# A change to a kernel

A Trainium2 kernel in raw Bass. Each change is traced through the code before it is run; then its result is given, and at the end why.

## The inputs

From the reference program:

~~~python
D_MODEL = 1024
BATCH = 1
SEQ = 1024
DEPTH = 1
DEC_BATCH = 8
DEC_SEQ = 8
PAST_LEN = 1024
PAGE_SIZE = 128
N_HEADS = 8
QK_NOPE = 64
QK_ROPE = 32
V_HEAD = 64
Q_RANK = 384
KV_RANK = 256
MLA_WIDTH = N_HEADS * V_HEAD
QK_SCALE = (QK_NOPE + QK_ROPE) ** -0.5
ROPE_BASE = 10000.0
Q_BLOCK = 128
N_GROUPS = 8
GROUP_DIM = 64
GMLP_WIDTH = N_GROUPS * GROUP_DIM
CHUNK = 128
OFF_KV = Q_RANK
OFF_KR = OFF_KV + KV_RANK
OFF_G = OFF_KR + QK_ROPE
IN_COLS = OFF_G + 2 * GMLP_WIDTH
MIX_WIDTH = MLA_WIDTH + GMLP_WIDTH
D_FF = -(-8 * D_MODEL // (3 * 256)) * 256
EPS = 1e-6
kernel_name = "hymba_mla_gmlp_decoder_step"
_drawn_inputs = setup_inputs
def setup_inputs(seed: int = 0) -> dict:
    key = jax.random.key(seed)
    ks = iter(jax.random.split(key, 32))
    f32 = jnp.float32
    def nrm(shape, scale):
        return jax.random.normal(next(ks), shape, f32) * scale
    def gain(shape):
        return 1.0 + 0.05 * jax.random.normal(next(ks), shape, f32)
    n_pages = PAST_LEN // PAGE_SIZE
    n_used = DEC_BATCH * n_pages
    n_pool = n_used + (n_used + 3) // 4
    page_table = jax.random.permutation(next(ks), n_pool)[:n_used].reshape(DEC_BATCH, n_pages).astype(jnp.int32)
    return {
        "x_prompt": nrm((BATCH, SEQ, D_MODEL), 1.0),
        "x_sample": nrm((DEC_BATCH, DEC_SEQ, D_MODEL), 1.0),
        "cache_ckv": nrm((DEPTH, n_pool, PAGE_SIZE, KV_RANK), 1.0),
        "cache_krope": nrm((DEPTH, n_pool, PAGE_SIZE, QK_ROPE), 1.0),
        "page_table": page_table,
        "norm1_g": gain((DEPTH, D_MODEL)),
        "w_in": nrm((DEPTH, D_MODEL, IN_COLS), D_MODEL ** -0.5),
        "q_norm_g": gain((DEPTH, Q_RANK)),
        "w_q_up": nrm((DEPTH, Q_RANK, N_HEADS * (QK_NOPE + QK_ROPE)), Q_RANK ** -0.5),
        "kv_norm_g": gain((DEPTH, KV_RANK)),
        "w_uk": nrm((DEPTH, KV_RANK, N_HEADS, QK_NOPE), KV_RANK ** -0.5),
        "w_uv": nrm((DEPTH, KV_RANK, N_HEADS, V_HEAD), KV_RANK ** -0.5),
        "v_norm_g": gain((DEPTH, GMLP_WIDTH)),
        "v_norm_b": nrm((DEPTH, GMLP_WIDTH), 0.02),
        "w_spatial": nrm((DEPTH, N_GROUPS, CHUNK, CHUNK), CHUNK ** -0.5),
        "b_spatial": 1.0 + nrm((DEPTH, N_GROUPS, CHUNK), 0.1),
        "out_norm_mla_g": gain((DEPTH, MLA_WIDTH)),
        "out_norm_gmlp_g": gain((DEPTH, GMLP_WIDTH)),
        "w_out": nrm((DEPTH, MIX_WIDTH, D_MODEL), MIX_WIDTH ** -0.5),
        "norm2_g": gain((DEPTH, D_MODEL)),
        "w_gate": nrm((DEPTH, D_MODEL, D_FF), D_MODEL ** -0.5),
        "w_up": nrm((DEPTH, D_MODEL, D_FF), D_MODEL ** -0.5),
        "w_down": nrm((DEPTH, D_FF, D_MODEL), D_FF ** -0.5),
        "final_norm_g": gain((D_MODEL,)),
    }
def setup_inputs(seed=0):
    import zlib
    import numpy as np
    out = dict(_drawn_inputs(seed))
    spreads = {}
    factors = {'v_norm_b': 2.873}
    for name, (base, spread) in spreads.items():
        noise = np.random.default_rng([zlib.crc32(name.encode()), seed]).standard_normal(out[name].shape)
        drawn = base * np.exp(spread * noise) if base else spread * noise
        out[name] = __import__('jax').numpy.asarray(drawn.astype(out[name].dtype))
    for name, factor in factors.items():
        out[name] = (out[name] * factor).astype(out[name].dtype)
    return out
~~~

## The kernel

This version passes the check below. Parts that the changes do not touch are left out, as marked.

~~~python
from contextlib import ExitStack
import concourse.bass as bass
from concourse import mybir
F32 = mybir.dt.float32
F32R = mybir.dt.float32r
I32 = mybir.dt.int32
ALU = mybir.AluOpType
ACT = mybir.ActivationFunctionType
AX = mybir.AxisListType
P = 128
D = 1024
SEQ = 1024
# ... lines 13 to 15 left out
KD = D // P
H = 8
NOPE, ROPE, VH = 64, 32, 64
# ... lines 19 to 53 left out
TURNS = NF // 2
HALF, SUB = T // 2, T // 4
KH = KD // 2
ROWS_OUT = [*range(KH, KD), *range(KH)]
OUT_STEPS = [(i, 2 * (i // KD) + c) for i in range(2 * KD - 2) for c in range(2)]
OUT_STEPS += [(i, c) for c in (2, 3) for i in (2 * KD - 2, 2 * KD - 1)]
ADDED_1, ADDED_2 = KD - 2, 2 * KD - 5
PROD = 7
SUMS = 14
GATE_UP = ((0, 2, 4), (1, 3, 6))
M2, M6, M4, M1, M3, M5, M7 = range(7)
A_TERMS = {M2: ((2, 1), (3, 1)), M6: ((2, 1), (0, -1)), M4: ((3, 1),), M1: ((0, 1), (3, 1)),
           M3: ((0, 1),), M5: ((0, 1), (1, 1)), M7: ((1, 1), (3, -1))}
# ... lines 67 to 75 stand in the diff
PASSES = PROD + 1
COLUMNS = ((HALF, HALF), (0, SUB), (SUB, SUB))
def rows(t):
    return P if t < NT - 1 else NS
def offsets(n):
    return [*range(0, n - P + 1, P)] + ([n - P] if n % P else [])
def tr_count(u):
    return 12 * (u // 2) + 4 * (u % 2)
# ... lines 84 to 92 left out
def build(nc, d):
    ctx = ExitStack()
    with ctx:
# ... lines 96 to 220 left out
        bufP, bufC = reg.put("bufP", [P, 2, HALF]), reg.put("bufC", [P, 2, HALF])
        bufD = Region(C0).put("bufD", [P, 2, HALF])
        reg = Region(B0, C0)
        ab = [reg.put(f"ab{b}", [P, TURNS, HALF]) for b in range(2)]
        reg = Region(A0, B0)
        ab += [reg.put(f"ab{b}", [P, TURNS, HALF]) for b in (2, 3)]
        bHL = [reg.put(f"bHL{r}", [P, 2, HALF], F32R) for r in range(RING)]
        bsum = reg.put("bsum", [P, 2, HALF])
        araw = Region(B0 + 3 * 16 * HALF * 2, C0).put("araw", [P, RING, 2, 512])
        aHL = [Region(S0 + 4096 * r).put(f"aHL{r}", [P, 2, 512], F32R) for r in range(2)]
        aHL += [Region(V0 + 8192 + 4096 * r).put(f"aHL{2 + r}", [P, 2, 512], F32R) for r in range(2)]
        part = Region(V0 + 16384, nc.sbuf_usable_end).put("part", [P, KH, HALF])
        a7, b7 = Region(B0).put("a7", [P, TURNS, 512]), ab[1]
        sqh = Region(A0).put("sqh", [P, KD, HALF])
        reg = Region(A0 + 4 * TURNS * HALF, A0 + 8 * TURNS * HALF)
        aHL += [reg.put(f"aHL{r}", [P, 2, 512], F32R) for r in range(4, 7)]
        sqy = reg.put("sqy", [P, KH, HALF])
        aHL[4:4] = [Region(B0 + 3 * 16 * HALF * 2 + 4096 * r).put(f"aHL{7 + r}", [P, 2, 512], F32R) for r in range(RING)]
# ... lines 239 to 246 left out
        def sem(name):
            return ctx.enter_context(nc.semaphore(name))
        ld_norm1, ld_const, ld_cs, ld_uk, ld_uv = (
            sem(n) for n in ("ld_norm1", "ld_const", "ld_cs", "ld_uk", "ld_uv"))
        ld_x = [sem(f"ld_x{c}") for c in range(len(CH1))]
        raw_full = [sem(f"raw_full{s}") for s in range(2)]
        cp_full = [sem(f"cp_full{s}") for s in range(CB)]
        out_v, out_ckv, out_ky = sem("out_v"), sem("out_ckv"), sem("out_ky")
        made, made_r, made_z, sp_masked, split_seen, split_hi, split_lo = (
            sem(n) for n in ("made", "made_r", "made_z", "sp_masked", "split_seen", "split_hi", "split_lo"))
        nm_sq, nm_sum, nm_pick, nm_column, nm_mean, nm_pow, nm_diag, nm_spread = (
            sem("nm_" + n) for n in ("sq", "sum", "pick", "column", "mean", "pow", "diag", "spread"))
        n1_x, n1_hi, n1_lo = (sem("n1_" + n) for n in ("x", "hi", "lo"))
        v_ready, v_gelu, v_b1, v_b2, v_ve, v_rv, v_n1, v_n2, v_fin, v_hi, v_lo = (
            sem("v_" + n) for n in ("ready", "gelu", "b1", "b2", "ve", "rv", "n1", "n2", "fin", "hi", "lo"))
        sp_ready, sp_free = sem("sp_ready"), sem("sp_free")
        u_ready, u_gelu, u_g, u_sq, u_ve, u_rv, u_gn, u_tr, u_out = (
            sem("u_" + n) for n in ("ready", "gelu", "g", "sq", "ve", "rv", "gn", "tr", "out"))
        z_ready, z_free = sem("z_ready"), sem("z_free")
        kr_a, kr_ok, kr_two, kr_hi, kr_lo = (sem("kr_" + n) for n in ("a", "ok", "two", "hi", "lo"))
        n2_x, n2_hi, n2_lo = (sem("n2_" + n) for n in ("x", "hi", "lo"))
        gen_ready, gen_free, gen_hi = sem("gen_ready"), sem("gen_free"), sem("gen_hi")
        q_nope, q_hi, q_lo, q_s = (sem("q_" + n) for n in ("nope", "hi", "lo", "s"))
        vg_ready, vg_hi, vg_free = sem("vg_ready"), sem("vg_hi"), sem("vg_free")
        s_ready, s_nm, s_exp, s_rc, s_pn, s_pd = (
            sem("s_" + n) for n in ("ready", "nm", "exp", "rc", "pn", "pd"))
        t_ready, t_hi, t_free, pv_x, o_free = (sem(n) for n in ("t_ready", "t_hi", "t_free", "pv_x", "o_free"))
        q4_ready, q4_e = sem("q4_ready"), sem("q4_e")
        s4_ready, s4_mk, s4_nm, s4_exp, s4_rc = (
            sem("s4_" + n) for n in ("ready", "mk", "nm", "exp", "rc"))
        t4_ready, t4_a, t4_b, t4_new, pv4, o4_tok, o4_ready, o4, a4, a4_e = (
            sem(n) for n in ("t4_ready", "t4_a", "t4_b", "t4_new", "pv4", "o4_tok", "o4_ready", "o4", "a4", "a4_e"))
        n3_x = sem("n3_x")
        m_hi, m_lo, w_ready, w_free = sem("m_hi"), sem("m_lo"), sem("w_ready"), sem("w_free")
        n4_sq, n4_added, rs_x = sem("n4_sq"), sem("n4_added"), sem("rs_x")
        x2_out = [sem(f"x2_out{j}") for j in range(2)]
        h2_x, t_x, x_hi, x_lo_d = (sem("x_" + n) for n in ("h2", "t", "hi", "lo_d"))
        ff_full = [sem(f"ff_full{r}") for r in range(RING)]
        s_add, cw_hi, cw_lo, prod = sem("s_add"), sem("cw_hi"), sem("cw_lo"), sem("prod")
        kept, added, gated, blocks = sem("kept"), sem("added"), sem("gated"), sem("blocks")
        act_out = [sem(f"act_out{b}") for b in range(4)]
        ab_full = [sem(f"ab_full{b}") for b in range(4)]
        a_sum, b_sum, dn_hi, dn_lo = (sem(n) for n in ("a_sum", "b_sum", "dn_hi", "dn_lo"))
        dn, dn_ev, y_add, y_last = (sem(n) for n in ("dn", "dn_ev", "y_add", "y_last"))
        n5_sq, n5_add, n5_t, n5_x = sem("n5_sq"), sem("n5_add"), sem("n5_t"), sem("n5_x")
        x2s = nc.dram_tensor("x2s", (P, KD, T), F32).ap()
        acts = nc.dram_tensor("acts", (4, TURNS, P, HALF), F32).ap()
        def z_banks(g, j):
            b = 2 * g + (0 if j in (0, 3, 4, 5) else 4)
            return b
        def pair(b):
            return ps[:, b:b + 2, 0:SUB]
# ... lines 299 to 303 left out
        def raw_loads(t):
            return 16 * (TURNS + sum(LOADS[v // TURNS] for v in range(t % RING, t + 1, RING)))
        def a_made(t):
            return TURNS * A_MADE.index(t // TURNS) + t % TURNS + 1
        def block_tile(b, k):
            n = TURNS * (b - 1) + k
            return ab_full[1 + n % 3], 16 * (n // 3 + 1)
        def weights_of(t):
            k = t % TURNS
            return aHL[t % RING] if t < LAST else aHL[(LAST + k) % RING] if k < RING else aHL[k]
        def highs(t, part):
            return 2 * t + 1 + part if t < LATE else LATE + t + 1
        def lows(t):
            return highs(t, 1)
        def wait_act(engine, b, k):
            if b:
                engine.wait_ge(*block_tile(b, k))
            else:
                engine.wait_ge(ab_full[0], 16 if k < TURNS - 1 else 32)
# ... lines 323 to 329 stand in the diff
                s = p - M7
                return b7[:, k, SUB * s:SUB * s + SUB]
            return bsum[:, b_sum_slot(t), :] if len(B_TERMS[p]) == 2 else ab[B_TERMS[p][0][0]][:, k, :]
        def b_sum_slot(t):
            return (sums_to(B_TERMS, t) - 1) % 2
        def b_sum_before(t):
            n = sums_to(B_TERMS, t)
# ... lines 337 to 339 left out
        def adds_to(p):
            return sum(len(TARGETS[v]) for v in range(p))
        def y_block(b):
            i, j = b // 2, b % 2
            return x2[:, KH * i:KH * i + KH, HALF * j:HALF * j + HALF]
# ... lines 345 to 352 left out
        def _(sp_):
# ... lines 354 to 357 left out
            def load_x(c):
                c0, n = CH1[c]
                sp_.dma_start(x1[:, :, c0:c0 + n], d["x"][:, :, c0:c0 + n]).then_inc(ld_x[c], 16)
# ... lines 361 to 392 left out
            def fetch(b, numbers):
                for j, page in enumerate(numbers):
# ... lines 395 to 420 left out
            def load_rows(j):
                sp_.dma_start(x2[:, 2 * j:2 * j + 2, :], d["x"][:, 2 * j:2 * j + 2, :]).then_inc(ld_x[j], 16)
# ... lines 423 to 435 left out
            def gate_up(i, b):
                src = d["w_gu"][bass.ds(4 * i + b, 1), :, :].rearrange("a p n -> (a p) n")
                sp_.dma_start(wraw[:, b, :], src).then_inc(ff_full[b], 16)
# ... lines 439 to 453 left out
            def store_act(i, b, x):
                dst = acts[b, bass.ds(i, 1), :, :].rearrange("a p n -> (a p) n")
                sp_.dma_start(dst, x).then_inc(act_out[b], 16)
            def turn(i, last=False):
                sp_.wait_ge(s_add, 4 * i + 3)
                sp_.wait_ge(cw_lo, PROD * i + 1)
                if last:
                    load_down(0)
                else:
                    gate_up(i + 1, 0)
                sp_.wait_ge(blocks, 4 * i + 1)
# ... lines 465 to 484 stand in the diff
                sp_.wait_ge(blocks, 4 * i + 3)
                store_act(i, 2, bufC[:, 1, :])
                sp_.wait_ge(blocks, 4 * i + 4)
                store_act(i, 1, bufP[:, 1, :])
            def load_ab0(k0, k1):
                if k0 == 0:
                    sp_.wait_ge(prod, 2 * PROD * (TURNS - 1) + 4)
                sp_.wait_ge(act_out[0], 16 * k1)
                sp_.dma_start(ab[0][:, k0:k1, :], acts[0, k0:k1, :, :].rearrange("t p n -> p t n")).then_inc(ab_full[0], 16)
            def load_tile(b, k):
                if b > 1 and k == 0:
                    sp_.wait_ge(prod, 2 * PROD * TURNS)
                sp_.wait_ge(act_out[b], 16 * (TURNS if k == TURNS - 1 else TURNS - 1))
                full, count = block_tile(b, k)
                if count > 16:
                    sp_.wait_ge(full, count - 16)
                sp_.dma_start(ab[b][:, k, :], acts[b, k, :, :]).then_inc(full, 16)
            def load_down(t):
                p, k = t // TURNS, t % TURNS
# ... lines 504 to 517 stand in the diff
                    turn(2 * i + (1 + r))
            turn(TURNS - 2)
            turn(TURNS - 1, last=True)
            rows_back = {2 * j + 1 + (0 if m >= KH else TURNS): m for m in range(KD) for j in (m % KH,)}
            for t in range(RING, LAST):
                sp_.wait_ge(dn_lo, 2 * (t - RING) + 1)
                load_down(t)
                n = t - RING
# ... lines 526 to 529 left out
                if n in rows_back:
# ... lines 531 to 533 left out
                    sp_.dma_start(x2[:, m, :], x2s[:, m, :]).then_inc(ld_x[m // 2], 16)
            for h, (c0, n) in enumerate(COLUMNS):
# ... lines 536 to 542 left out
        def _(pool):
            def split(n, hi, lo, width=1024, turns=0, i=0):
# ... lines 545 to 548 left out
                pool.tensor_scalar(hi, r, 1.0, 0.0, ALU.mult, ALU.add).then_inc(split_hi, 1)
                if lo is not None:
                    pool.wait_ge(split_hi, n + 1 + turns * i)
                    pool.tensor_tensor(lo, r, hi, ALU.subtract).then_inc(split_lo, 1)
# ... lines 553 to 556 left out
            def add_squares(i):
# ... lines 558 to 560 left out
                pool.tensor_tensor(sqa[:, :], sqa[:, :], sqb[:, i % 2, :], ALU.add).then_inc(n4_added, 1)
# ... lines 562 to 582 left out
            for t in range(NT + 1):
# ... lines 584 to 595 left out
                if t >= 2:
                    w = t - 2
                    pool.wait_ge(v_hi, w + 1)
                    pool.tensor_tensor(vL[:, w, :], vf[:, w, :], vH[:, w, :], ALU.subtract).then_inc(v_lo, 1)
# ... lines 600 to 628 left out
            def query_lo(p):
                for hh in range(2):
                    for c, (c0, n) in enumerate(CH):
# ... lines 632 to 634 left out
                        pool.tensor_tensor(qL[:, hh, c0:c0 + n], qt_[:, j % 3, 0:n],
                                           qH[:, hh, c0:c0 + n], ALU.subtract).then_inc(q_lo, 1)
# ... lines 637 to 647 left out
            pool.tensor_tensor(kL[NOPE:P, 1, :], kr[NOPE:P, 0:SEQ], kH[NOPE:P, 1, :],
                               ALU.subtract).then_inc(kr_lo, 1)
# ... lines 650 to 681 left out
            def add_quarter(c):
# ... lines 683 to 685 left out
                pool.tensor_tensor(sqa[:, cols], sqa[:, cols], sqb[:, 0, cols], ALU.add).then_inc(n4_added, 1)
            def weights_low(i, j, par):
                pool.wait_ge(cw_hi, PROD * i + j + 1)
                w = ws[(par + j) % 2]
                pool.tensor_tensor(w[:, 1, :], w_source(j), w[:, 0, :], ALU.subtract).then_inc(cw_lo, 1)
# ... lines 691 to 712 left out
        def _(pe):
# ... lines 714 to 723 left out
            def spread(j, bank, n):
                pe.wait_ge(nm_diag, j + 1)
                for i, o in enumerate(offsets(n)):
# ... lines 727 to 810 left out
            for m in range(KQ + KC + 1):
                pe.wait_ge(split_lo, N_IN + m + 1)
                s = m % 2
                for c, (c0, n) in enumerate(CH):
# ... lines 815 to 945 left out
            def sample_scores(g):
# ... lines 947 to 957 left out
                for r in range(KC):
                    for part in range(2):
                        for i in range(2):
                            b = 2 * g + i
                            nc.tensor.matmul(ps[NS * i:NS * i + NS, bank + part, :].rearrange("p (g n) -> p g n", g=4),
                                             qlat[:, r, NS * b:NS * b + NS],
                                             cp[b % CB][:, 4 * part:4 * part + 4, P * r:P * r + P],
                                             start=r == 0, stop=False)
                for part in range(2):
                    for j in range(BLOCKS):
                        n = slice(ROPE * j, ROPE * j + ROPE)
                        for i in range(2):
                            b = 2 * g + i
                            out = ps[NS * i:NS * i + NS, bank + part, :].rearrange("p (g n) -> p g n", g=4)
                            nc.tensor.matmul(out[:, :, n], qz[j // 2][:, j % 2, b, :],
                                             cp[b % CB][:, 4 * part:4 * part + 4, 2 * KVR:REC],
# ... lines 974 to 1053 left out
            def row_sums(g, bank, sources, at):
                for i, o in enumerate(at):
                    for x, src in enumerate(sources):
# ... lines 1057 to 1059 left out
            for q, (i, c) in enumerate(OUT_STEPS):
# ... lines 1061 to 1072 left out
                for j, k in enumerate(MIXED):
# ... lines 1074 to 1083 left out
                elif q == 2 * KD + 2:
                    pe.wait_ge(nm_diag, J_N4 + 1)
                    for x in range(2):
                        for j, o in enumerate(offsets(SUB)):
# ... lines 1088 to 1165 left out
            def token_sums(h, sources, bank, n, gap):
                for x, src in enumerate(sources):
                    for i, o in enumerate(offsets(n)):
# ... lines 1169 to 1171 left out
            def token_spread(h, banks):
                pe.wait_ge(nm_diag, J_N5 + h + 1)
                n = COLUMNS[h][1]
                for x, b in enumerate(banks):
                    for c in range(0, SUB, P):
                        a, z = SUB * x + c, min(SUB * x + c + P, SUB * x + SUB)
                        while a < z:
                            i = next(i for i, o in enumerate(offsets(n)) if o <= a < o + P)
                            o = offsets(n)[i]
                            e = min(z, o + P)
                            last = nc.tensor.matmul(ps[:, b, a - SUB * x:e - SUB * x], ones[:, :],
                                                    diag5[:, i, a - o:e - o], start=True, stop=True)
                            a = e
                last.then_inc(nm_spread, 1)
# ... lines 1186 to 1192 stand in the diff
                    token_spread(0, (5, 7))
                elif t == LATE + 5:
                    pe.wait_ge(n5_add, 9)
                    token_sums(1, [sqt[:, 0, 0, :]], 0, SUB, 0)
                elif t == LATE + 8:
                    token_spread(1, (2,))
                pe.wait_ge(dn_lo, lows(t))
                w, x = weights_of(t), bHL[t % RING]
                for o in range(KH):
                    if p == M7 + 1 and k == 0:
# ... lines 1203 to 1205 left out
                        pe.wait_ge(dn_ev, KH * (p - 1) + o + 1)
                    elif k == 0:
                        pe.wait_ge(added, SUMS * TURNS + o - 3)
                    at = slice(P * o, P * o + P)
                    for s in range(2) if p < M7 else (p - M7,):
                        cols = slice(SUB * s, SUB * s + SUB) if p < M7 else slice(0, SUB)
                        last = mm3(ps[:, 2 * o + s, 0:SUB], w[:, 0, at], w[:, 1, at], x[:, 0, cols], x[:, 1, cols],
# ... lines 1213 to 1219 stand in the diff
                    if o == 0:
                        pe.wait_ge(y_last, KH + i + 1)
                        nc.tensor.matmul(ps[:, 1 + 2 * i, 500:501], sqy[:, 0, SUB + c:SUB + c + P], ones[:, 0:1],
                                         start=True, stop=False)
                    last = nc.tensor.matmul(ps[:, 1 + 2 * i, 500:501], sqt[:, 1, o, c:c + P], ones[:, 0:1],
                                            start=False, stop=o == KH - 1)
            last.then_inc(nm_sum, 1)
# ... lines 1227 to 1229 left out
        def _(act):
# ... lines 1231 to 1234 left out
            def squares1(c):
                c0, n = CH1[c]
                act.wait_ge(ld_x[c], 16)
# ... lines 1238 to 1318 left out
            for c, (c0, n) in enumerate(CH):
# ... lines 1320 to 1365 left out
            def move_weighed(u):
                p, hh, blk = u // 4, u // 2 % 2, u % 2
                act.wait_ge(pv_x, tr_count(u + 1))
                part = slice(VH * hh, VH * hh + VH)
                hi(aT[part, p, 512 * blk:512 * blk + 512], ps[part, 6 + u % 2, :]).then_inc(o_free, 1)
# ... lines 1371 to 1485 left out
            def weights_high(i, j, par):
# ... lines 1487 to 1490 left out
                if j in (0, 1, 5):
                    b = {0: 0, 1: 1, 5: 3}[j]
                    act.wait_ge(ff_full[b], 16 * i + 16)
# ... lines 1494 to 1513 left out
            def silu(i, x, sums):
                act.wait_ge(added, SUMS * i + sums)
                nc.scalar.activation(x, x, ACT.Silu).then_inc(gated, 1)
# ... lines 1517 to 1536 left out
            silu(0, bufC[:, 0, :], 1)
# ... lines 1538 to 1541 left out
            silu(0, bufD[:, 0, :], 7)
            weights_high(1, 0, 1)
            silu(0, bufC[:, 0, :], 11)
            silu(0, bufP[:, 0, :], 13)
            def down_high(t):
                p, k = t // TURNS, t % TURNS
                if t >= LAST + RING:
                    act.wait_ge(dn_lo, 2 * LAST)
                    act.wait_ge(b_sum, sums_to(B_TERMS, LAST + TURNS - 1))
                elif t >= RING:
                    step_done(act, t - RING)
                elif t < 2:
                    act.wait_ge(cw_lo, PROD * (TURNS - 1) + 4)
                    act.wait_ge(s_add, 4 * TURNS)
                else:
                    act.wait_ge(prod, 2 * PROD * TURNS - 2)
# ... lines 1558 to 1564 stand in the diff
                if t < RING:
                    act.wait_ge(prod, 2 * PROD * TURNS - (0 if t else 2))
                elif t >= LAST + RING:
                    step_done(act, t - RING)
                if p >= M7:
                    act.wait_ge(b_sum, sums_to(B_TERMS, LAST + k))
                    x = act_of(t)
                elif len(B_TERMS[p]) == 2:
                    act.wait_ge(b_sum, sums_to(B_TERMS, t))
                    x = act_of(t)
                else:
                    b = B_TERMS[p][0][0]
                    wait_act(act, b, k)
                    x = ab[b][:, k, :]
                hi(bHL[t % RING][:, 0, 0:SUB if p >= M7 else HALF], x).then_inc(dn_hi, 1)
            def step_done(engine, t):
                p, k = t // TURNS, t % TURNS
                if k == TURNS - 1:
                    engine.wait_ge(dn, sums_done(p, KH - 1))
                else:
                    engine.wait_ge(dn, (TURNS - 1 + KH) * p + k + 1)
            def turn(i, par, last=False):
                weights_high(i, 1, par)
                keep_p1(i, 0)
                weights_high(i, 2, par)
                keep_p1(i, 1)
                silu(i, bufC[:, 0, :], 1)
# ... lines 1592 to 1603 stand in the diff
                for r in range(2):
                    turn(2 * i + (1 + r), 1 - r)
            turn(TURNS - 2, 1)
            turn(TURNS - 1, 0, last=True)
            act_high(1)
            def keep_product(p):
                if p == 0:
                    act.wait_ge(act_out[1], 16 * TURNS)
                    act.wait_ge(act_out[3], 16 * TURNS)
                else:
                    act.wait_ge(y_add, adds_to(p))
                for o in range(KH):
                    act.wait_ge(dn, sums_done(p, o))
                    hi(halves(part[:, o, :]), pair(2 * o)).then_inc(dn_ev, 1)
# ... lines 1618 to 1620 left out
            for t in range(2, STEPS):
                if t < LATE:
                    down_high(t)
                act_high(t)
                if t % TURNS == RING - 2 and TURNS <= t < LATE:
                    keep_product(t // TURNS - 1)
                if t == LAST + 1:
                    act.wait_ge(dn_lo, 2 * LAST)
                    act.wait_ge(b_sum, sums_to(B_TERMS, LAST + TURNS - 1))
                    act.wait_ge(y_add, adds_to(M5))
# ... lines 1631 to 1638 stand in the diff
                    for x in range(2):
                        hi(rs5[:, SUB * x:SUB * x + SUB], ps[:, 5 + 2 * x, 0:SUB]).then_inc(rs_x, 1)
                elif t == LATE + 4:
                    act.wait_ge(y_last, KH)
                    square(sqt[:, 0, :, :], slice(0, KH), slice(0, SUB), n5_sq)
            for o in range(KH):
                act.wait_ge(y_last, KH + o + 1)
                square(sqt[:, 1, o, :], o, slice(SUB, HALF), n5_t)
        @block.vector
        def _(dve):
            def scaled(out, x, gain, factor):
                return nc.vector.scalar_tensor_tensor(out, x, gain, factor, ALU.mult, ALU.mult)
            def columns(j, bank, width, n, picked=diag):
# ... lines 1652 to 1665 left out
                nc.vector.tensor_reduce(sums[:, 0:k], picked[:, 0:k, :], AX.X, ALU.add).then_inc(nm_column, 1)
                dve.wait_ge(nm_column, j + 1)
                nc.vector.tensor_scalar(ms[:, j % 4, 0:k], sums[:, 0:k], 1.0 / width, EPS,
                                        ALU.mult, ALU.add).then_inc(nm_mean, 1)
# ... lines 1670 to 1682 left out
            def norm1(c):
# ... lines 1684 to 1686 left out
                for k in range(KD + 1):
# ... lines 1688 to 1690 left out
                    if k:
                        dve.wait_ge(n1_hi, KD * c + k)
                        nc.vector.tensor_tensor(hL[:, k - 1, c0:c0 + n], x1[:, k - 1, c0:c0 + n],
                                                hH[:, k - 1, c0:c0 + n], ALU.subtract).then_inc(n1_lo, 1)
            def weights_lo(n, lo, hi):
                dve.wait_ge(split_hi, n + 1)
                nc.vector.tensor_tensor(lo, raw[:, n % 2, :], hi, ALU.subtract).then_inc(split_lo, 1)
# ... lines 1698 to 1704 left out
            for t in range(NT + 1):
                if t == 2:
                    norm1(3)
                if t < NT:
# ... lines 1709 to 1714 left out
                    nc.vector.tensor_scalar(ve[0:m, t % 4:t % 4 + 1], mv[0:m, s, 1:2], EPS, None,
                                            ALU.add).then_inc(v_ve, 1)
                if t >= 1:
# ... lines 1718 to 1720 left out
                    nc.vector.tensor_scalar(x, x, mv[0:m, w % 2, 0:1], rv[0:m, w % 4:w % 4 + 1], ALU.subtract,
# ... lines 1722 to 1725 left out
                    nc.vector.tensor_tensor(x, x, vgb[0:m, 1, :], ALU.add).then_inc(v_fin, 1)
# ... lines 1727 to 1729 left out
            for g in range(G):
                dve.wait_ge(sp_ready, g + 1)
                nc.vector.tensor_scalar(mix[:, 0:8, GD * g:GD * g + GD],
                                        ps[:, 4 + g % 4, :].rearrange("p (c n) -> p c n", c=8),
                                        bs[:, g:g + 1], None, ALU.add).then_inc(sp_free, 1)
            dve.wait_ge(sp_ready, G + 1)
            grp = "p (g n) -> p g n"
            nc.vector.tensor_tensor(mix[0:NS, 8, :].rearrange(grp, g=G), ps[0:NS, 4, :].rearrange(grp, g=G),
                                    bs8[:, :].unsqueeze(2).broadcast_to((NS, G, GD)), ALU.add).then_inc(sp_free, 1)
            dve.wait_ge(sp_free, G + 1)
            for t in range(NT + 1):
# ... lines 1741 to 1745 left out
                if t >= 1:
# ... lines 1747 to 1749 left out
                    nc.vector.tensor_scalar(ve[0:m, s], ssq[0:m, s], 1.0 / GW, EPS, ALU.mult,
                                            ALU.add).then_inc(u_ve, 1)
# ... lines 1752 to 1765 left out
            def low2(j):
# ... lines 1767 to 1769 left out
                nc.vector.tensor_tensor(lo[:, :, c0:c0 + n], x[:, :, c0:c0 + n], h[:, :, c0:c0 + n],
                                        ALU.subtract).then_inc(n2_lo, 1)
# ... lines 1772 to 1775 left out
            def rope_key(c):
# ... lines 1777 to 1786 left out
                nc.vector.tensor_tensor(kr[NOPE:QK, cols], kr[NOPE:QK, cols], qr2[NOPE:QK, 0:n],
                                        ALU.add).then_inc(kr_ok, 1)
# ... lines 1789 to 1797 left out
            nc.vector.tensor_tensor(kL[NOPE:P, 0, :], kr[NOPE:P, 0:SEQ], kH[NOPE:P, 0, :],
                                    ALU.subtract).then_inc(kr_lo, 1)
            def move_gen(p, i):
# ... lines 1801 to 1811 left out
                else:
                    c0 = 512 * i
                    for hh in range(2):
                        dve.wait_ge(gen_hi, 4 * p + 2 * i + hh + 1)
                        ins = nc.vector.tensor_tensor(kL[0:NOPE, hh, c0:c0 + 512],
                                                      ps[NOPE * hh:NOPE * hh + NOPE, i % 4, :],
                                                      kH[0:NOPE, hh, c0:c0 + 512], ALU.subtract)
                    ins.then_inc(gen_free, 1)
            def move_values(p):
                flat = "p x n -> p (x n)"
                for j in range(2):
                    dve.wait_ge(vg_hi, 2 * p + j + 1)
                    nc.vector.tensor_tensor(hvL[:, 4 * j:4 * j + 4, :].rearrange(flat), ps[:, 4 + j, :],
                                            hvH[:, 4 * j:4 * j + 4, :].rearrange(flat),
                                            ALU.subtract).then_inc(vg_free, 1)
# ... lines 1827 to 1846 left out
            def move_turned(u):
                blk = u % 2
                for kt in range(4 * (blk + 1)):
# ... lines 1850 to 1857 left out
                    nc.vector.tensor_tensor(pTL[:, x % 4, c0:512], ps[:, 4 + x % 2, c0:512],
                                            pTH[:, x % 4, c0:512], ALU.subtract).then_inc(t_free, 1)
# ... lines 1860 to 1878 left out
            def sample_max(g):
# ... lines 1880 to 1882 left out
                nc.vector.tensor_tensor(new, new, smask[:, g, :], ALU.add).then_inc(s4_mk, 1)
# ... lines 1884 to 1935 left out
            def mixed_low(c, js):
                cols = slice(SUB * c, SUB * c + SUB)
                for j in js:
# ... lines 1939 to 1941 left out
                    nc.vector.scalar_tensor_tensor(mL[:, k, cols], x[:, k % KG, cols], gain[:, k % KG:k % KG + 1],
                                                   mH[:, k, cols], ALU.mult, ALU.subtract).then_inc(m_lo, 1)
            def add_rows(q):
# ... lines 1945 to 1947 left out
                dve.wait_ge(ld_x[m // 2], 32)
                dve.wait_ge(w_ready, q + 1)
                nc.vector.tensor_tensor(x, x, ps[:, q % 4, 0:SUB], ALU.add).then_inc(w_free, 1)
# ... lines 1951 to 1963 left out
            def weight_sums(i):
                a, s2 = wraw, wsum
                dve.wait_ge(ff_full[2], 16 * i + 16)
                dve.wait_ge(ff_full[3], 16 * i + 16)
                if not (isinstance(i, int) and i == 0):
                    dve.wait_ge(cw_lo, PROD * i - 3)
                nc.vector.tensor_tensor(s2[:, 0, :], a[:, 2, :], a[:, 3, :], ALU.add).then_inc(s_add, 1)
                dve.wait_ge(ff_full[0], 16 * i + 16)
                dve.wait_ge(s_add, 4 * i + 1)
                nc.vector.tensor_tensor(s2[:, 1, :], s2[:, 0, :], a[:, 0, :], ALU.subtract).then_inc(s_add, 1)
                nc.vector.tensor_tensor(a[:, 2, :], a[:, 0, :], a[:, 2, :], ALU.subtract).then_inc(s_add, 1)
            def last_sum(i):
                dve.wait_ge(cw_lo, PROD * i + 2)
                dve.wait_ge(s_add, 4 * i + 2)
                nc.vector.tensor_tensor(wraw[:, 1, :], wraw[:, 1, :], wsum[:, 1, :],
                                        ALU.subtract).then_inc(s_add, 1)
            def row_means(g, bank, out):
                dve.wait_ge(nm_sum, J_N4 + g + 1)
                k = out.shape[1]
                nc.vector.tensor_scalar(out, ps[:, bank, 500:500 + k], 1.0 / D, EPS,
                                        ALU.mult, ALU.add).then_inc(nm_mean, 1)
# ... lines 1985 to 1990 left out
            def operand_low(j, x, cols, his):
                dve.wait_ge(x_hi, his)
                nc.vector.tensor_tensor(xL[j][:, :, cols], x, xH[j][:, :, cols], ALU.subtract).then_inc(x_lo_d, 1)
            def rows_low(j, x, ks):
                for k in ks:
                    dve.wait_ge(x_hi, (7, 12)[j - 4] + k)
                    nc.vector.tensor_tensor(xL[j][:, k, :], x[:, k, :], xH[j][:, k, :],
                                            ALU.subtract).then_inc(x_lo_d, 1)
# ... lines 1999 to 2006 left out
            def add_squares(i):
                dve.wait_ge(n4_sq, i + 1)
                dve.wait_ge(n4_added, ADDED_1 + i - KD - 1)
                nc.vector.tensor_tensor(sqa[:, :], sqa[:, :], sqb[:, i % 2, :], ALU.add).then_inc(n4_added, 1)
# ... lines 2011 to 2029 left out
            def weights_low(j):
                dve.wait_ge(cw_hi, j + 1)
                nc.vector.tensor_tensor(ws[j % 2][:, 1, :], w_source(j), ws[j % 2][:, 0, :],
                                        ALU.subtract).then_inc(cw_lo, 1)
# ... lines 2034 to 2040 left out
            def t1(s):
                dve.wait_ge(h2_x, (3 + 2 * s) * KH)
                dve.wait_ge(x_lo_d, 1)
                nc.vector.tensor_tensor(b11[:, :, halfs[s]], b12[:, :, halfs[s]], b11[:, :, halfs[s]],
                                        ALU.subtract).then_inc(t_x, 1)
            def t2(s):
                dve.wait_ge(h2_x, 6 * KH)
                dve.wait_ge(x_lo_d, 3 + s)
                nc.vector.tensor_tensor(b11[:, :, halfs[s]], b22[:, :, halfs[s]], b11[:, :, halfs[s]],
                                        ALU.subtract).then_inc(t_x, 1)
# ... lines 2051 to 2063 left out
            def summed(i, out, x, g, b, count, sums):
                dve.wait_ge(prod, 2 * PROD * i + count)
                dve.wait_ge(added, SUMS * i + sums)
                nc.vector.tensor_tensor(halves(out[:, g, :]), halves(x[:, g, :]), pair(b + 2 * g),
                                        ALU.add).then_inc(added, 1)
            def block11(i, g):
                dve.wait_ge(kept, 2 * i + (g + 1))
                if isinstance(i, int) and i == 0:
                    dve.wait_ge(prod, 3 + g)
                    nc.vector.tensor_tensor(halves(bufC[:, g, :]), halves(bufP[:, g, :]), pair(4 + 2 * g),
                                            ALU.add).then_inc(added, 1)
                else:
# ... lines 2076 to 2079 left out
                    summed(i, bufC, bufP, g, 4, 3 + g, 0)
            def u2(i, g):
                summed(i, bufP, bufP, g, 0, 7 + g, g + 1)
            def u3(i, g):
# ... lines 2084 to 2087 left out
                summed(i, bufC, bufP, g, 0, 9 + g, g + 3)
            def block22_u4(i, g):
# ... lines 2090 to 2096 left out
                summed(i, bufD, bufC, g, 4, 5 + g, g + 5)
                summed(i, bufP, bufP, g, 4, 5 + g, 2 * g + 7)
            def block21(i, g):
                summed(i, bufC, bufC, g, 0, 11 + g, 2 * g + 7)
# ... lines 2101 to 2106 left out
            def t3(ks):
                dve.wait_ge(h2_x, 6 * KH)
                dve.wait_ge(t_x, 4)
                nc.vector.tensor_tensor(b12[:, ks, :], b22[:, ks, :], b12[:, ks, :], ALU.subtract).then_inc(t_x, 1)
# ... lines 2111 to 2126 left out
            times(0, bufC, 1, 2)
            dve.wait_ge(x_lo_d, 6)
            nc.vector.tensor_tensor(b21, b21, b11, ALU.subtract).then_inc(t_x, 1)
# ... lines 2130 to 2136 left out
            for k in range(KH):
                dve.wait_ge(x_hi, 11)
                nc.vector.tensor_tensor(xL[6][:, k, :], b22[:, k, :], xH[6][:, k, :], ALU.subtract).then_inc(x_lo_d, 1)
# ... lines 2140 to 2143 left out
            times(0, bufC, 3, 12)
# ... lines 2145 to 2147 left out
            def turn(i, last=False):
# ... lines 2149 to 2152 left out
                times(i, bufC, 1, 2)
                for g in range(2):
                    u2(i, g)
                for g in range(2):
                    u3(i, g)
                for g in range(2):
                    block22_u4(i, g)
                times(i, bufD, 2, 10)
# ... lines 2161 to 2171 stand in the diff
                    down_low(1)
                times(i, bufP, 4, 14)
# ... lines 2174 to 2186 stand in the diff
                terms = () if p >= M7 else B_TERMS[p]
                if p == M5:
                    nc.vector.tensor_tensor(b7[:, k, :], ab[2][:, k, :], ab[3][:, k, :], ALU.add).then_inc(b_sum, 1)
                elif len(terms) == 2:
                    if (before := b_sum_before(t)) is not None:
                        dve.wait_ge(dn_lo, 2 * before + 2)
                    for b, _ in terms:
                        wait_act(dve, b, k)
                    nc.vector.tensor_tensor(bsum[:, b_sum_slot(t), :], ab[terms[0][0]][:, k, :],
                                            ab[terms[1][0]][:, k, :],
                                            ALU.add if terms[1][1] > 0 else ALU.subtract).then_inc(b_sum, 1)
            def down_low(t):
                if t < LATE:
                    dve.wait_ge(dn_hi, highs(t, 0))
                    w = weights_of(t)
                    nc.vector.tensor_tensor(w[:, 1, :], w_down(t), w[:, 0, :], ALU.subtract).then_inc(dn_lo, 1)
# ... lines 2203 to 2217 stand in the diff
            turn(TURNS - 2)
            turn(TURNS - 1, last=True)
            def fold(x, rows, ready):
                dve.wait_ge(n5_sq, ready)
                nc.vector.tensor_tensor(x[:, 0:rows, :], x[:, 0:rows, :], x[:, rows:2 * rows, :],
                                        ALU.add).then_inc(n5_add, 1)
            def token_means(h):
# ... lines 2225 to 2227 left out
                nc.vector.tensor_scalar(ms5[:, h, 0:k], total, 1.0 / D, EPS,
                                        ALU.mult, ALU.add).then_inc(nm_mean, 1)
# ... lines 2230 to 2245 left out
            def add_last(s, o):
                dve.wait_ge(dn, sums_done(M7 + s, o))
                dve.wait_ge(y_add, adds_to(M7))
                x = x2[:, o, SUB * s:SUB * s + SUB]
                nc.vector.tensor_tensor(x, x, ps[:, 2 * o + s, 0:SUB], ALU.add).then_inc(y_last, 1)
            for t in range(2, STEPS):
                down_sum(t)
# ... lines 2253 to 2277 stand in the diff
                    for k in range(2):
                        scale_y(0, k)
                elif t == LATE + 5:
                    fold(sqt[:, 0, :, :], 2, 4)
                    dve.wait_ge(n5_add, 7)
                    fold(sqt[:, 0, :, :], 1, 4)
                    dve.wait_ge(n5_add, 8)
                    nc.vector.tensor_tensor(sqt[:, 0, 0, :], sqt[:, 0, 0, :], sqy[:, 0, 0:SUB],
                                            ALU.add).then_inc(n5_add, 1)
                elif t in (LATE + 4, LATE + 6, LATE + 7):
                    k = 2 * (t - LATE - 4) + 2 if t == LATE + 4 else 2 * (t - LATE - 4)
                    for k in range(k, k + 2):
                        scale_y(0, k)
                elif t == LATE + 9:
                    token_means(1)
            down_low(STEPS - 1)
# ... lines 2294 to 2307 left out
def kernel(**inputs):
# ... lines 2309 to 2353 left out
    arr["w_dn"] = a["w_down"][0].reshape(TURNS, 2, P, 2, 512).transpose(3, 1, 0, 2, 4).reshape(4, TURNS, P, 512)
# ... lines 2355 to 2390 left out
~~~

## The check

Each version is built for the chip and then run in the instruction-level simulator with its race detector on. The run must end, and the outputs must be finite and agree with the reference within bounds. A version can fail by a data race, a semaphore race, a deadlock, NaN or inf, wrong values, a read of memory that it has not written, or a refusal by the build. The simulator fills memory that was never written with NaN and refuses most reads of bytes that still belong to an earlier tile.

## Change 1, to the kernel above

~~~diff
--- before.py
+++ after.py
@@ -67,9 +67,10 @@
 B_TERMS = {M2: ((0, 1),), M6: ((0, 1), (1, 1)), M4: ((2, 1), (0, -1)), M1: ((0, 1), (3, 1)),
            M3: ((1, 1), (3, -1)), M5: ((3, 1),), M7: ((2, 1), (3, 1))}
 TARGETS = {M2: ((2, 1), (3, -1)), M6: ((3, 1),), M4: ((0, 1), (2, 1)), M1: ((0, 1), (3, 1)),
-           M3: ((1, 1), (3, 1)), M5: ((0, -1), (1, 1)), M7: ((0, 1),)}
+           M3: ((1, 1), (3, 1)), M5: ((1, 1), (0, -1)), M7: ((0, 1),)}
 STEPS = (PROD + 1) * TURNS
 RING = 4
+SLOTS = (0, 2, 3, 1)
 LAST, LATE = STEPS - 2 * TURNS, STEPS - TURNS
 A_MADE = (M2, M6, M1, M7, M5)
 LOADS = {p: 3 if p == M3 else 0 if p == M7 else len(A_TERMS[p]) for p in range(PROD)}
@@ -323,7 +324,7 @@
         def sums_to(terms, t):
             return sum(len(terms[v // TURNS]) == 2 for v in range(t + 1))
         def w_down(t):
-            return a7[:, t % TURNS, :] if t >= LAST else araw[:, t % RING, 0, :]
+            return a7[:, t % TURNS, :] if t >= LAST else araw[:, SLOTS[t % RING], 0, :]
         def act_of(t):
             p, k = t // TURNS, t % TURNS
             if p >= M7:
@@ -465,20 +466,20 @@
                 store_act(i, 0, bufC[:, 1, :])
                 sp_.wait_ge(cw_lo, PROD * i + 5)
                 if last:
-                    load_down(2)
+                    load_down(1)
                 else:
                     gate_up(i + 1, 2)
                 sp_.wait_ge(cw_lo, PROD * i + 6)
                 if last:
-                    load_down(3)
                     load_ab0(0, TURNS - 1)
+                    load_down(2)
                 else:
                     gate_up(i + 1, 3)
                 sp_.wait_ge(blocks, 4 * i + 2)
                 store_act(i, 3, bufD[:, 1, :])
                 sp_.wait_ge(cw_lo, PROD * i + 7)
                 if last:
-                    load_down(1)
+                    load_down(3)
                     load_ab0(TURNS - 1, TURNS)
                 else:
                     gate_up(i + 1, 1)
@@ -504,14 +505,14 @@
                 if p == M7:
                     return
                 for x, (a, _) in enumerate(A_TERMS[p]):
-                    sp_.dma_start(araw[:, t % RING, x, :], d["w_dn"][a, k, :, :]).then_inc(ff_full[t % RING], 16)
+                    sp_.dma_start(araw[:, SLOTS[t % RING], x, :], d["w_dn"][a, k, :, :]).then_inc(ff_full[SLOTS[t % RING]], 16)
                 if p == M3:
                     if k == 0:
                         sp_.wait_ge(b_sum, sums_to(B_TERMS, t - 1))
                         sp_.wait_ge(dn_hi, 2 * TURNS * M1)
                         sp_.wait_ge(dn_lo, 2 * TURNS * M1)
-                    sp_.dma_start(a7[:, k, :], d["w_dn"][1, k, :, :]).then_inc(ff_full[t % RING], 16)
-                    sp_.dma_start(araw[:, t % RING, 1, :], d["w_dn"][3, k, :, :]).then_inc(ff_full[t % RING], 16)
+                    sp_.dma_start(a7[:, k, :], d["w_dn"][1, k, :, :]).then_inc(ff_full[SLOTS[t % RING]], 16)
+                    sp_.dma_start(araw[:, SLOTS[t % RING], 1, :], d["w_dn"][3, k, :, :]).then_inc(ff_full[SLOTS[t % RING]], 16)
             turn(0)
             with sp_.Fori(0, (TURNS - 3) // 2) as i:
                 for r in range(2):
@@ -1186,7 +1187,7 @@
             for t in range(STEPS):
                 p, k = t // TURNS, t % TURNS
                 if t == LAST + 7:
-                    pe.wait_ge(n5_add, 6)
+                    pe.wait_ge(n5_add, 4)
                     pe.wait_ge(dn_ev, KH * M7)
                     token_sums(0, [sqh[:, 0, :]], 1, HALF, 0)
                 elif t == LAST + 9:
@@ -1213,7 +1214,7 @@
                                    k == 0, k == TURNS - 1)
                     if k == TURNS - 1 or o == KH - 1:
                         last.then_inc(dn, 1)
-            pe.wait_ge(n5_add, 2)
+            pe.wait_ge(n5_add, 6)
             for o in range(KH):
                 pe.wait_ge(n5_t, o + 1)
                 for i, c in enumerate(offsets(SUB)):
@@ -1558,7 +1559,7 @@
                 if len(A_TERMS[p]) == 2:
                     act.wait_ge(a_sum, a_made(t))
                 else:
-                    act.wait_ge(ff_full[t % RING], raw_loads(t))
+                    act.wait_ge(ff_full[SLOTS[t % RING]], raw_loads(t))
                 hi(weights_of(t)[:, 0, :], w_down(t)).then_inc(dn_hi, 1)
             def act_high(t):
                 p, k = t // TURNS, t % TURNS
@@ -1592,12 +1593,12 @@
                 for j in (3, 4, 5, 6):
                     weights_high(i, j, par)
                 silu(i, bufD[:, 0, :], 7)
-                silu(i, bufC[:, 0, :], 11)
                 if last:
                     down_high(0)
                     act_high(0)
                     down_high(1)
-                else:
+                silu(i, bufC[:, 0, :], 11)
+                if not last:
                     weights_high(i + 1, 0, 1 - par)
                 silu(i, bufP[:, 0, :], 13)
             with act.Fori(0, (TURNS - 3) // 2) as i:
@@ -1631,8 +1632,8 @@
                     square(sqy[:, :, :], slice(KH, KD), slice(0, HALF), n5_sq)
                 elif t == LAST + 3:
                     square(sqh[:, KH:KD, :], slice(KH, KD), half1, n5_sq)
-                elif t == LAST + 5:
-                    act.wait_ge(y_add, adds_to(M7))
+                elif t == LAST + 4:
+                    act.wait_ge(y_add, adds_to(M5) + 1)
                     square(sqh[:, 0:KH, :], slice(0, KH), half1, n5_sq)
                 elif t == LATE + 1:
                     act.wait_ge(nm_spread, J_N5 + 1)
@@ -2161,11 +2162,10 @@
                 if last:
                     down_sum(0)
                     down_sum(1)
+                    down_low(0)
                 for g in range(2):
                     block21(i, g)
                 times(i, bufC, 3, 12)
-                if last:
-                    down_low(0)
                 for g in range(2):
                     block12(i, g)
                 if last:
@@ -2174,13 +2174,13 @@
             def down_sum(t):
                 p, k = t // TURNS, t % TURNS
                 if p < M7 and len(A_TERMS[p]) == 2:
-                    dve.wait_ge(ff_full[t % RING], raw_loads(t))
-                    x = araw[:, t % RING, :, :]
+                    dve.wait_ge(ff_full[SLOTS[t % RING]], raw_loads(t))
+                    x = araw[:, SLOTS[t % RING], :, :]
                     nc.vector.tensor_tensor(x[:, 0, :], x[:, 0, :], x[:, 1, :],
                                             ALU.add if A_TERMS[p][1][1] > 0 else ALU.subtract).then_inc(a_sum, 1)
                 elif p == M3:
-                    dve.wait_ge(ff_full[t % RING], raw_loads(t))
-                    nc.vector.tensor_tensor(a7[:, k, :], a7[:, k, :], araw[:, t % RING, 1, :],
+                    dve.wait_ge(ff_full[SLOTS[t % RING]], raw_loads(t))
+                    nc.vector.tensor_tensor(a7[:, k, :], a7[:, k, :], araw[:, SLOTS[t % RING], 1, :],
                                             ALU.subtract).then_inc(a_sum, 1)
             def act_sum(t):
                 p, k = t // TURNS, t % TURNS
@@ -2203,15 +2203,15 @@
                 dve.wait_ge(dn_hi, highs(t, 1))
                 x = bHL[t % RING][:, :, 0:SUB if t >= LAST else HALF]
                 nc.vector.tensor_tensor(x[:, 1, :], act_of(t), x[:, 0, :], ALU.subtract).then_inc(dn_lo, 1)
-            def add_parts(p):
+            def add_part(p, x):
+                b, sign = TARGETS[p][x]
                 dve.wait_ge(dn_ev, KH * (p + 1))
-                for x, (b, sign) in enumerate(TARGETS[p]):
-                    for j in range(2):
-                        dve.wait_ge(ld_x[2 * (b // 2) + j], 64)
-                    if adds_to(p) + x:
-                        dve.wait_ge(y_add, adds_to(p) + x)
-                    nc.vector.tensor_tensor(y_block(b), y_block(b), part[:, :, :],
-                                            ALU.add if sign > 0 else ALU.subtract).then_inc(y_add, 1)
+                for j in range(2):
+                    dve.wait_ge(ld_x[2 * (b // 2) + j], 64)
+                if adds_to(p) + x:
+                    dve.wait_ge(y_add, adds_to(p) + x)
+                nc.vector.tensor_tensor(y_block(b), y_block(b), part[:, :, :],
+                                        ALU.add if sign > 0 else ALU.subtract).then_inc(y_add, 1)
             with dve.Fori(0, (TURNS - 3) // 2) as i:
                 for r in range(2):
                     turn(2 * i + (1 + r))
@@ -2253,25 +2253,25 @@
                 act_sum(t)
                 if t >= 3:
                     down_low(t - 1)
-                if t % TURNS == RING - 1 and TURNS <= t < LATE:
-                    add_parts(t // TURNS - 1)
-                if t == LAST + 4:
-                    fold(sqy, 2, 1)
-                    dve.wait_ge(n5_add, 1)
-                    fold(sqy, 1, 1)
+                if TURNS <= t < LATE and t % TURNS in range(RING - 1, RING - 1 + len(TARGETS[t // TURNS - 1])):
+                    add_part(t // TURNS - 1, t % TURNS - RING + 1)
+                if t == LAST + 5:
+                    fold(sqh[:, KH:KD, :], 2, 2)
                 elif t == LAST + 6:
-                    fold(sqh[:, KH:KD, :], 2, 2)
-                elif t == LAST + 8:
                     fold(sqh[:, 0:KH, :], 2, 3)
-                    dve.wait_ge(n5_add, 4)
+                elif t == LAST + 7:
+                    dve.wait_ge(n5_add, 2)
                     nc.vector.tensor_tensor(sqh[:, 0:2, :], sqh[:, 0:2, :], sqh[:, KH:KH + 2, :],
                                             ALU.add).then_inc(n5_add, 1)
-                    dve.wait_ge(n5_add, 5)
+                    dve.wait_ge(n5_add, 3)
                     fold(sqh, 1, 3)
                 elif t == LATE:
                     token_means(0)
                 elif t == LATE + 1:
                     token_diagonals(0)
+                    fold(sqy, 2, 1)
+                    dve.wait_ge(n5_add, 5)
+                    fold(sqy, 1, 1)
                 elif t == LATE + 3:
                     for o in range(KH):
                         add_last(0, o)
~~~

### Trace

1. Hunks in order.
 - H1: `TARGETS[M5]` swaps its two terms; `SLOTS = (0, 2, 3, 1)` is new.
 - H2: `w_down` indexes `araw` by `SLOTS[t % RING]`.
 - H3: SP's last turn loads steps 1, 2, 3 where it loaded 2, 3, 1; `load_ab0(0, TURNS - 1)` now precedes a load.
 - H4: `load_down` uses `SLOTS` for `araw` and `ff_full`.
 - H5, H6: PE waits `n5_add` 4 at LAST+7 and 6 at the tail.
 - H7: ACT's `ff_full` wait is indexed through `SLOTS`.
 - H8: ACT's last turn runs `down_high(0)`, `act_high(0)`, `down_high(1)` before silu 11.
 - H9: the square of `sqh[0:KH]` moves to LAST+4 and waits `adds_to(M5) + 1`.
 - H10: DVE's `down_low(0)` moves before `block21`.
 - H11: `down_sum` uses `SLOTS`.
 - H12: `add_parts` becomes `add_part`, one add per call.
 - H13: the adds are spread over steps and the folds are reordered.

2. Constants. `D_FF` is 2816, so TURNS = 11, STEPS = 88, LAST = 66, LATE = 77; T = 1088, HALF = 544, SUB = 272, KH = 4. Product order is M2=0, M6=1, M4=2, M1=3, M3=4, M5=5, M7=6.

3. H2, H4, H7, H11: do writer, readers and semaphore name one slot? All use `SLOTS[t % RING]`, a permutation, so steps t and t-4 share a slot. Each slot received 11 `gate_up` loads. Step 1 uses slot 2: `raw_loads(1)` = 16*(11+2) = 208, and `load_down(1)` adds two loads to `ff_full[2]`. Steps 2 and 3 use slots 3 and 1, also 208. A middle trip, t = 44 (M3, k = 0), puts three loads on slot 0, and `LOADS[M3]` = 3. Reuse is held by `sp_.wait_ge(dn_lo, 2 * (t - RING) + 1)`, the weight low of t-4. The names agree.

4. `aHL[4..7]` lie over `araw` slots 0..3 and are written at t = 70..73. Under the new map the last M5 steps 62, 63, 64, 65 hold slots 3, 1, 0, 2. Could t = 72 overwrite slot 2 while step 65 still reads it? `down_high` at t >= 70 waits `dn_lo` 2*LAST = 132, which is `lows(65)`. That covers every slot, whatever the permutation.

5. H3: does each load overwrite a freed `wraw` slot? After `cw_lo` +5, `load_down(1)` writes slot 2, where `gate_up(i + 1, 2)` would. After +6, `load_down(2)` writes slot 3. After +7, `load_down(3)` writes slot 1. These are the same slots under the same waits as the other branch. Step 0 stays on slot 0.
 Can `load_ab0` block SP? It waits `prod` 2*7*10+4 = 144, products 0 and 1 of turn 10, and ten stores on `act_out[0]`. Neither depends on `load_down(2)` or `load_down(3)`.

6. H8 and H10: is there a cycle around the last turn? DVE, before `block21`, runs `down_sum(0)` and `down_sum(1)` (`ff_full[0]`, `ff_full[2]` at 208). SP issues the load for `ff_full[2]` after `blocks` 41 and `cw_lo` 75, and block 41 came from `times(i, bufC, 1, 2)`. DVE then waits `dn_hi` 1 and 2.
 ACT, after silu 7 (`added` 147, made by the first `block22_u4`), runs `down_high(0)`, needing `cw_lo` 74, `s_add` 44 and `a_sum` 1. `act_high(0)` needs `prod` 152 and `ab_full[0]` 16. `prod` 152 is product 5. `block21` reads counts 11 and 12, that same product, from banks 0 to 3; those were last emptied by `u3`, already issued. So `prod` 152 does not depend on `block21`.
 `load_ab0` sits on SP before the `blocks` 42 wait and, beside its own waits in step 5, needs only `cw_lo` 76. ACT then issues `down_high(1)` (`a_sum` 2, already made) and silu 11 (`added` 151, `block21(0)`), which DVE reaches after `down_low(0)`. No cycle. The place of `last_sum` in the turn is in left-out lines, and it is not moved.

7. Do the moved writes lose an order? `down_low(0)` writes the low halves of `aHL[0]` and `bHL[0]`. It follows `dn_hi` 1 (after `cw_lo` 74 and `s_add` 44) and `dn_hi` 2 (after `prod` 152). Formerly `block21` gave it only `prod` 152 as well, and `added` counts concern bufC, bufD and bufP. `ab[0][:, 0, :]` reaches DVE ordered through ACT's `ab_full` wait. What occupied those bytes before is in left-out lines, but the PE order is not weakened. `down_low(1)` still needs `act_high(1)`, which follows silu 13 and so `block12(0)`, issued before it.

8. H1, H12, H13: the adds. Lengths are 2,1,2,2,2,2,1, so `adds_to(M5)` = 9 and `adds_to(M7)` = 11. After product 0 the calls come at t = 14 and 15. After M6 there is one call, at t = 25. After M5, t%11 = 3 and 4 give t = 69 and 70. No target is dropped; the signs stay +1 for block 1 and -1 for block 0. Each add waits the previous `y_add`.
 Can `part` be overwritten between two adds? `keep_product(p)` waits `adds_to(p)`, every add of earlier products. At t = 68 it waits 9, reached at t = 59.

9. H9: is block 1 final at `y_add` 10? It is a target of M3 and M5 only, and M5's block-1 add is now number 10. That covers rows 0..KH of the second half. Add 11 writes the first half's columns, disjoint bytes. ACT at t = 70 waits for DVE's t = 69 add, which needs `dn_ev` 24 from ACT's t = 68 and `down_low(68)`, both earlier. `ab[2]` under `sqh` was released by the `b_sum` wait at LAST+1.

10. Folds. `n5_sq`: sqy is 1, upper sqh 2, lower sqh 3. At t = 71 the upper fold makes `n5_add` 1, at t = 72 the lower makes 2. At t = 73 the wait for 2 precedes the cross add (3), and the wait for 3 precedes the last fold (4). The Trainium skill warns that consecutive Vector instructions do not secure read-after-write; every dependent pair has a wait.
 PE at t = 73 waits 4. DVE's t = 73 needs `down_low(72)`, hence ACT's step 72 and PE's step 68. That closes.
 At LATE+1 sqy gives 5, then 6 after a wait for 5. At LATE+5 the counts are 7, 8, 9, with the sqy read behind the wait for 8, and PE expects 9. The tail's wait of 6 is exactly sqy done.

11. PE at LAST+9 (t = 75) waits for diagonals that DVE makes at t = 78. DVE gets there needing `act_high(77)`, whose `step_done(73)` PE has passed. The moved sqy folds come after `token_diagonals(0)` and wait only `n5_sq` 1, so this chain gains no edge.

12. Weighing. No fault was found. The riskiest new access is the early `down_low(0)` in the last turn, with ACT's down steps ahead of silu 11; `prod` 152 and `dn_hi` 2 close it. Next is the square at LAST+4, closed by `adds_to(M5) + 1` with the swapped targets. A pass is expected; the remaining doubt lies in left-out lines.

Verdict before the run: it passes the check (chance of passing: 89 in 100).

### Result

The version failed with a semaphore race.

~~~text
SemaphoreRace: Activation (I-11828) waits for semaphore $238 ab_full0 >= 16, which can be met by SP (I-1467) (incremented it to 16) and also by SP (I-1476) (incremented it to 32): on hardware the wait may pass after either.
~~~

## Trying a fix

Activation's wait is `act_high(0)`: `wait_act` asks `ab_full[0]` for 16. SP's increment to 16 belongs to `load_ab0(0, TURNS - 1)`, that to 32 to `load_ab0(TURNS - 1, TURNS)`. The second load waits for `blocks` 42, `cw_lo` 77 and `act_out[0]` 176. None follows the first load's completion or Activation's wait, so 16 can be made of increments from both DMAs. The change moved `act_high(0)` before silu 11 and the first load before `load_down(2)`. That likely exposed a gap which the older schedule hid, the wait then coming after both loads. A repair can order the second increment after the first. A wait at the second issue does so for every step k below 10, as `load_tile` does with `count - 16`. No other printed load shows the slip.

~~~diff
--- before.py
+++ after.py
@@ -491,4 +491,6 @@
                 if k0 == 0:
                     sp_.wait_ge(prod, 2 * PROD * (TURNS - 1) + 4)
+                else:
+                    sp_.wait_ge(ab_full[0], 16)
                 sp_.wait_ge(act_out[0], 16 * k1)
                 sp_.dma_start(ab[0][:, k0:k1, :], acts[0, k0:k1, :, :].rearrange("t p n -> p t n")).then_inc(ab_full[0], 16)
~~~

The second load is issued only after the first has fully counted, so the increment to 32 follows the one that every wait for 16 counts. SP cannot lock: the first load is already issued, and `load_down(3)` stands before the new wait. The last stores of blocks 43 and 44 come later, and nothing before them needs those. The remaining risk is another fault of the early down steps that this message hid. Chance of passing: 85 in 100.

The patched version passed the check.

The run confirms that holding back the second load removes the race and that SP does not lock; the patched version was not run on a chip. It shows nothing about how the older schedule passed. The printed lines do not bear out that the wait there came after both loads: they tie it only to a load issued between the two. The patch cures the fault and keeps the whole change. It gives up the overlap of the two `ab[0]` loads and holds the stores after them. Asking for 32 at every k in `wait_act` is another place to mend it (not run).

## Why change 1 failed

The deciding rule is that of a wait for at least a count: unless increments that are sure to have landed before the wait is reached already meet it, an increment which it did not count must be ordered after the wait, or after the increments that it counted. The second load had neither order. Both loads and the wait also stand in the passing kernel, where silu 11 came before `act_high(0)`. That silu waits for `block21(0)`, which DVE issues after `down_sum(1)`, and `down_sum(1)` waits for `load_down(1)`. In the passing kernel SP issued `load_down(1)` after the first `ab[0]` load. The Trainium skill's DMA page says that a semaphore increment lands only after every earlier write of its engine, so the first load had likely landed before Activation reached the wait. H8 took the wait out from behind silu 11, and H3 put `load_down(1)` before the first `ab[0]` load, so this chain was broken at both ends.

A chip could be harmed (not run): the Trainium skill's DMA page says each engine posts its +1 separately, so two loads in flight can together fill the count while part of the first is missing. Activation would then split stale bytes of `ab[0]`.

The trace in hindsight. Step 5 asked of the pair only "Can `load_ab0` block SP?". Step 6 then wrote "`act_high(0)` needs `prod` 152 and `ab_full[0]` 16", taking 16 as proof of the first load. Step 7 leaned on it again: "ordered through ACT's `ab_full` wait". No step asked what else increments `ab_full[0]`.

The printed code answers: both calls end in `.then_inc(ab_full[0], 16)`, and `wait_act` tells them apart only by 16 and 32. H8 moved exactly this wait ahead of silu 11, and H3 reordered the loads around it, so both needed a race check as well as the cycle check they got. Step 12's claim that `prod` 152 and `dn_hi` 2 close the early steps left out the semaphore guarding the data read. The patched version adds the missing wait between the two loads.

To carry over. When a change moves a wait on a semaphore that two DMAs raise in turn, or reorders the loads around it, list every increment and look for what orders the second DMA's increment after the first DMA's increments or after the wait, and for what made the first land before the wait was reached; checking only for a cycle is not enough.
